# A change to a kernel

A Trainium2 kernel in Tile. Each change is traced through the code before it is run; then its result is given, and at the end why.

## The reference

~~~python
import numpy as np
def setup_inputs():
    batch, n_heads, seq, head_dim = 8, 12, 1024, 64
    return {
        "attn_weights": np.random.randn(batch, n_heads, seq, seq).astype(np.float32),
        "v": np.random.randn(batch, n_heads, seq, head_dim).astype(np.float32),
    }
def reference(attn_weights: np.ndarray, v: np.ndarray) -> np.ndarray:
    return np.einsum('bhqs,bhsd->bhqd', attn_weights, v).astype(np.float32)
import numpy as _np_drawn
_drawn = setup_inputs
def setup_inputs():
    _np_drawn.random.seed(5946337)
    return _drawn()
~~~

## The kernel

This version passes the check below.

~~~python
from contextlib import ExitStack
import concourse.bass as bass
import concourse.tile as tile
from concourse import bass_utils, mybir
from concourse.bass import ds, ts
from concourse._compat import with_exitstack
@with_exitstack
def kernel_body(
    ctx: ExitStack,
    tc: tile.TileContext,
    attn_weights: bass.AP,
    v: bass.AP,
    out: bass.AP,
):
    nc = tc.nc
    fp32 = mybir.dt.float32
    bf16 = mybir.dt.bfloat16
    PE, DVE, ACT = (getattr(mybir.EngineType, x) for x in ("PE", "DVE", "Activation"))
    B, H, Q, S = attn_weights.shape
    D = v.shape[-1]
    NH = B * H
    P = 128
    VH = 4
    VP = P // VH
    G = Q // VP // 2
    GH = G // 2
    HP = P // 2
    KW = S // (2 * P)
    SB = S // P
    VB = S // VP // SB
    NV = NH // VH
    NU = 2 * NV
    HELD_FROM = NV - 8
    BY_SYNC = NV - 4
    NO = 8 + 2
    V_SLOT = 4
    V_AT_ONCE = 4
    V_LOADS = {2: 2, **{q: V_AT_ONCE for q in range(V_AT_ONCE, NV, V_AT_ONCE)}}
    HALVED = NU - 2
    TOGETHER = 8
    BURSTS = {8: ((0, 8),), 16: ((8, 2), (10, 6))}
    def slot(q):
        return q % NO
    attn_q = attn_weights.rearrange("b (hq four) (p r) s -> (b hq) (four p) (r s)", four=VH, p=VP)
    out_q = out.rearrange("b (hq four) (p r) d -> (b hq) (four p) (r d)", four=VH, p=VP)
    out_h = out.rearrange("b h q d -> (b h) q d")
    def out_n(q, fours):
        return out_h[ds(q * VH, fours * VH)].rearrange(
            "(n four) (p r) d -> (four p) n (r d)", four=VH, p=VP
        )
    v_h = v.rearrange("b h q d -> (b h) q d")
    def v_n(q, fours):
        return v_h[ds(q * VH, fours * VH)].rearrange(
            "(n four) (p r) d -> (four p) n (r d)", four=VH, p=VP
        )
    def on_dve(g):
        return g % 8 in (0, 2, 4, 5, 7)
    def count_of(g):
        return sum(on_dve(x) == on_dve(g) for x in range(g + 1))
    PER_DVE = sum(on_dve(g) for g in range(G))
    PER_ACT = G - PER_DVE
    sem = tc.alloc_semaphore
    sb = lambda name, shape, dt: nc.alloc_sbuf_tensor(name, shape, dt).ap()
    ident = sb("ident", [P, P], fp32)
    spread = sb("spread", [P, VB, P], bf16)
    abf = [sb(f"abf{i}", [P, G, S], bf16) for i in range(2)]
    at = sb("at", [P, G, KW, P, 2], bf16)
    vr = sb("vr", [P, V_AT_ONCE, VB, SB * D], bf16)
    vbf = sb("vbf", [P, SB, VH, D], bf16)
    ot = sb("ot", [P, GH, P], fp32)
    osb = sb("osb", [P, NO, 2 * G, D], fp32)
    v32 = osb[:, ds(V_SLOT, 2)].rearrange("p n r d -> p n (r d)")
    bank = [nc.alloc_psum_tensor(f"bank{i}", [P, 512], fp32).ap() for i in range(8)]
    pt = [b.rearrange("p (k j) -> p k j", k=KW) for b in bank[:4]]
    po = bank[4:6]
    px = bank[6:8]
    s_abf = [sem(f"s_abf{i}") for i in range(2)]
    s_second = {n: sem(f"s_second{n}") for n in range(HALVED, NU)}
    s_v0, s_v = sem("s_v0"), sem("s_v")
    s_osb = sem("s_osb")
    s_held, s_end = sem("s_held"), sem("s_end")
    s_t = {True: sem("s_t_dve"), False: sem("s_t_act")}
    s_sp, s_m = sem("s_sp"), sem("s_m")
    s_back = sem("s_back")
    s_cp = [sem(f"s_cp{g}") for g in range(G - 4)]
    s_last, s_ot, s_vbf = sem("s_last"), sem("s_ot"), sem("s_vbf")
    s_out, s_fin = sem("s_out"), sem("s_fin")
    s_const, s_vr = sem("s_const"), sem("s_vr")
    s_half, s_free = sem("s_half"), sem("s_free")
    nc.sync.dma_start(out=v32[:, 0], in_=v_n(0, 1)[:, 0])
    with tc.tile_critical(sync_engine=mybir.EngineType.Pool, no_gpsimd_drain=True):
        pe = nc.tensor
        def transpose_g(a, g, n):
            if g >= 4:
                pe.wait_ge(s_cp[g - 4], n)
            words = a[:, g].bitcast(fp32).rearrange("p (c k) -> p k c", k=KW)
            for k in range(KW):
                last = pe.matmul(
                    out=pt[g % 4][:, k],
                    lhsT=words[:, k],
                    rhs=ident,
                    is_transpose=True,
                    start=(k == 0),
                    stop=(k == KW - 1),
                )
            last.then_inc(s_t[on_dve(g)])
        def spread_v(n, banks):
            for h, ps in enumerate(banks):
                rows = ds(h * VP, VP)
                for b in range(VB):
                    last = pe.matmul(
                        out=ps,
                        lhsT=spread[rows, b],
                        rhs=vr[rows, n, b],
                        start=(b == 0),
                        stop=(b == VB - 1),
                    )
                last.then_inc(s_sp)
        def transpose_back(parts=((0, 4, px[0]), (4, 4, px[1]))):
            for j0, jn, ps in parts:
                for j in range(jn):
                    last = pe.matmul(
                        out=ps[:, ds(j * P, P)],
                        lhsT=ot[:, j0 + j],
                        rhs=ident,
                        is_transpose=True,
                        start=(j == 0),
                        stop=(j == jn - 1),
                    )
                last.then_inc(s_back)
        def multiply(outs, h, half):
            n = 0
            for kw in range(KW):
                for par in range(2):
                    last = pe.matmul(
                        out=outs,
                        lhsT=vbf[:, 2 * kw + par, h],
                        rhs=at[:, ds(half * GH, GH), kw, ds(h * VP, VP), par],
                        start=(n == 0),
                        stop=(n == SB - 1),
                    )
                    n += 1
            return last
        def pe_unit(i, n, both, loaded, it):
            pe.wait_ge(*loaded)
            for g in range(G):
                if g == GH:
                    pe.wait_ge(s_half, n)
                transpose_g(abf[i], g, n)
            pe.wait_ge(s_ot, both)
            if i == 0:
                pe.wait_ge(s_vr, it)
                which = pe.snap((it - 1) % V_AT_ONCE)
                with pe.If(which > 1):
                    with pe.If(which > 2):
                        spread_v(3, po + px)
                    with pe.Else():
                        spread_v(2, po + px)
                with pe.Else():
                    with pe.If(which > 0):
                        spread_v(1, po + px)
                    with pe.Else():
                        spread_v(0, po + px)
                pe.wait_ge(s_vbf, it * 4)
            transpose_back()
            pe.wait_ge(s_last, both)
            for hp in range(2):
                for h in range(2):
                    for half in range(2):
                        outs = po[hp][ds(half * D, D), ds(h * GH * VP, GH * VP)]
                        last = multiply(outs, 2 * hp + h, half)
                last.then_inc(s_m)
        pe.wait_ge(s_const, 3 + VH)
        with nc.Fori(1, NV + 1, 1, engines=(PE,)) as it:
            loaded = pe.snap(it * 16)
            second = pe.snap(it * 2)
            first = pe.snap(second - 1)
            both = pe.snap(it * 4)
            pe_unit(0, first, pe.snap(both - 2), (s_abf[0], loaded), it)
            pe_unit(1, second, both, (s_abf[1], loaded), it)
        pe.wait_ge(s_ot, 2 * (NU + 1))
        transpose_back()
        def engine(dve):
            eng = nc.vector if dve else nc.scalar
            copy = nc.vector.tensor_copy if dve else nc.scalar.copy
            per = PER_DVE if dve else PER_ACT
            e = 0 if dve else 1
            def spread_copy(h, ps, count):
                eng.wait_ge(s_sp, count)
                copy(
                    out=vbf[:, :, h], in_=ps.rearrange("p (k d) -> p k d", k=SB)
                ).then_inc(s_vbf)
            def back_copy(rows, j0, jn, ps, count):
                eng.wait_ge(s_back, count)
                return copy(
                    out=rows.rearrange("p (half j) d -> p j half d", half=2)[:, ds(j0, jn)],
                    in_=ps[:, ds(0, jn * P)].rearrange("p (j half d) -> p j half d", half=2, d=D),
                )
            def rows_of(n):
                return osb[:, slot(n // 2), ds(n % 2 * G, G)]
            def back_copies(rows, count, free=None):
                if free is not None:
                    eng.wait_ge(s_free, free)
                for k in range(2):
                    last = back_copy(rows, 4 * k, 4, px[k], count + k + 1)
                last.then_inc(s_out)
            def copy_g(g, count):
                eng.wait_ge(s_t[dve], count)
                ins = copy(
                    out=at[:, g].rearrange("c k j two -> c (k j two)"),
                    in_=bank[g % 4].bitcast(bf16),
                )
                if g < G - 4:
                    ins.then_inc(s_cp[g])
                elif g == (G - 1 if dve else G - 2):
                    ins.then_inc(s_last)
            def product(count):
                eng.wait_ge(s_m, count)
                copy(
                    out=ot.rearrange("c j (h p) -> c h j p", h=VH)[:, ds(2 * e, 2)],
                    in_=po[e].rearrange("c (h j p) -> c h j p", h=2, j=GH),
                ).then_inc(s_ot)
            mine = [g for g in range(G) if on_dve(g) == dve]
            def unit(n, base, rows, free):
                of_t, of_sp, of_back, of_m = base
                for g in mine:
                    copy_g(g, of_t + (n * per + count_of(g)))
                if n % 2 == 0:
                    spread_copy(e, po[e], of_sp + (2 * n + e + 1))
                    spread_copy(2 + e, px[e], of_sp + (2 * n + e + 3))
                if not dve:
                    back_copies(rows, of_back + 2 * n, free)
                product(of_m + (2 * n + e + 1))
            un = 4
            with nc.Fori(1, NU // un + 1, 1, engines=(DVE if dve else ACT,)) as it:
                base = [eng.snap(it * (un * k) - un * k) for k in (per, 2, 2, 2)]
                if dve:
                    for n in range(un):
                        unit(n, base, None, None)
                else:
                    first = eng.snap((it * 2 - 2) % NO)
                    second = eng.snap((it * 2 - 1) % NO)
                    before = eng.snap((it * 2 + (NO - 3)) % NO)
                    free = eng.snap(it + 0)
                    for n, q in enumerate((before, first, first, second)):
                        rows = osb[:, ds(q, 1), ds((n - 1) % 2 * G, G)].rearrange(
                            "p one r d -> p (one r) d"
                        )
                        unit(n, base, rows, free if n == 1 else None)
            k = 1 - e
            back_copy(rows_of(NU - 1), 4 * k, 4, px[k], 2 * NU + k + 1).then_inc(s_fin)
        nc.vector.memset(ident, 0.0).then_inc(s_const)
        nc.vector.memset(spread, 0.0).then_inc(s_const)
        for h in range(2):
            nc.vector.memset(ot[:, :, ds(h * HP, HP)], 0.0).then_inc(s_ot)
        for half in range(2):
            last = nc.vector.tensor_copy(
                out=vr[:, 0, ds(half * (VB // 2), VB // 2)].rearrange("p b x -> p (b x)"),
                in_=v32[:, 0, ds(half * (SB * D * VB // 2), SB * D * VB // 2)],
            )
        last.then_inc(s_vr)
        engine(True)
        engine(False)
        nc.scalar.wait_ge(s_held, 16 * (BY_SYNC - HELD_FROM) // 2)
        pool = nc.gpsimd
        def load_attn(n):
            pieces = [(0, G)] if n < HALVED else [(0, GH), (GH, GH)]
            for g0, gn in pieces:
                pool.dma_start(
                    out=abf[n % 2][:, ds(g0, gn)].rearrange("p g s -> p (g s)"),
                    in_=attn_q[n // 2][:, ds((n % 2 * G + g0) * S, gn * S)],
                ).then_inc(s_abf[n % 2] if g0 == 0 else s_second[n], 16)
        def load_v(q, fours):
            pool.dma_start(
                out=vr[:, ds(q % V_AT_ONCE, fours)].rearrange("p n b x -> p n (b x)"),
                in_=v_n(q, fours),
            ).then_inc(s_v, 16)
        def store(q, fours, eng, done):
            eng.wait_ge(s_out, 2 * (q + fours) + 1)
            at_slot = osb[:, ds(slot(q), fours)].rearrange("p n r d -> p n (r d)")
            eng.dma_start(
                out=out_n(q, fours), in_=at_slot,
                **({"single_packet": True} if eng is pool and fours == 2 else {}),
            ).then_inc(done, 16)
        def store_2(q):
            store(q, 2, pool, s_held)
        load_attn(0)
        load_attn(1)
        tc.wait_critical_data_deps()
        pool.wait_ge(s_const, 2)
        pool.affine_select(
            out=ident,
            in_=ident,
            compare_op=mybir.AluOpType.not_equal,
            fill=1.0,
            base=0,
            pattern=[[-1, P]],
            channel_multiplier=1,
        ).then_inc(s_const)
        for h in range(VH):
            pool.wait_ge(s_const, h + 3)
            pool.affine_select(
                out=spread[ds(h * VP, VP)],
                in_=spread[ds(h * VP, VP)],
                compare_op=mybir.AluOpType.not_equal,
                fill=1.0,
                base=0,
                pattern=[[1, VB], [-1, P]],
                channel_multiplier=VB,
            ).then_inc(s_const)
        for n in range(NU - 2):
            q, i = n // 2, n % 2
            if i == 0 and q + 1 in V_LOADS:
                pool.wait_ge(s_sp, 4 * (q + 1))
                load_v(q + 1, V_LOADS[q + 1])
            pool.wait_ge(s_t[True], (n + 1) * PER_DVE)
            load_attn(n + 2)
            if n == 0:
                pool.wait_ge(s_v0, 16)
                pool.tensor_copy(
                    out=vr[:, 1].rearrange("p b x -> p (b x)"), in_=v32[:, 1]
                ).then_inc(s_vr)
            if i == 0 and q % TOGETHER == 0 and 0 < q <= HELD_FROM:
                for q0, fours in BURSTS[q]:
                    store(q0, fours, pool, s_osb)
        for q in range(HELD_FROM, BY_SYNC, 2):
            store_2(q)
        pool.drain()
        nc.sync.dma_start(out=v32[:, 1], in_=v_n(1, 1)[:, 0]).then_inc(s_v0, 16)
        nc.sync.sem_inc(s_free, NO // 2)
        nc.sync.sem_inc(s_half, HALVED)
        for k in range(1, NV // 2):
            if 2 * k in V_LOADS:
                nc.sync.wait_ge(s_v, 16 * (1 + list(V_LOADS).index(2 * k)))
                nc.sync.sem_inc(s_vr, V_LOADS[2 * k])
            stored = 2 * (k - 1)
            if stored % TOGETHER == 0 and 0 < stored <= HELD_FROM:
                nc.sync.wait_ge(s_osb, 16 * sum(len(BURSTS[x]) for x in BURSTS if x <= stored))
                nc.sync.sem_inc(s_free, TOGETHER // 2)
        for n in range(HALVED, NU):
            nc.sync.wait_ge(s_second[n], 16)
            nc.sync.sem_inc(s_half)
        nc.sync.wait_ge(s_osb, 16 * sum(len(x) for x in BURSTS.values()))
        store(NV - 4, 2, nc.sync, s_end)
        store(NV - 2, 1, nc.sync, s_end)
        nc.sync.wait_ge(s_fin, 2)
        nc.sync.wait_ge(s_out, NU)
        nc.sync.dma_start(
            out=out_q[NV - 1], in_=osb[:, slot(NV - 1)].rearrange("p r d -> p (r d)")
        ).then_inc(s_end, 16)
        landed = nc.scalar.alloc_register("landed")
        nc.scalar.reg_mov(landed, 16 * 3)
    tc.keep_in_program_order(nc.scalar.wait_ge(s_end, nc.scalar.snap(landed)))
    tc.keep_in_program_order(nc.scalar.sem_inc(s_end, 1))
_INS = ['attn_weights', 'v']
_OUTS = [((8, 12, 1024, 64), 'float32')]
def kernel(**inputs):
    import numpy as _np
    import concourse.bacc as _bacc
    import concourse.tile as _tile
    from concourse import mybir as _mybir
    from concourse.bass_utils import run_bass_kernel_spmd as _run
    nc = _bacc.Bacc("TRN2", target_bir_lowering=False, num_devices=1)
    arrays, args = {}, []
    for name in _INS:
        a = _np.ascontiguousarray(inputs[name])
        if a.dtype.kind in "iu":
            a = a.astype(_np.int64)
        arrays[f"in_{name}_dram"] = a
        args.append(nc.dram_tensor(f"in_{name}_dram", a.shape, _mybir.dt.from_np(a.dtype), kind="ExternalInput").ap())
    for i, (shape, dtype) in enumerate(_OUTS):
        dt = _mybir.dt.from_np(_np.dtype(dtype))
        args.append(nc.dram_tensor(f"out_{i}_dram", shape, dt, kind="ExternalOutput").ap())
    with _tile.TileContext(nc) as tc:
        kernel_body(tc, *args)
    r = _run(nc, [arrays], core_ids=[0])
    got = tuple(r.results[0][f"out_{i}_dram"] for i in range(len(_OUTS)))
    return got[0]
~~~

## The check

Each version is built for the chip and then run in the instruction-level simulator with its race detector on. The run must end, and the outputs must be finite and agree with the reference within bounds. A version can fail by a data race, a semaphore race, a deadlock, NaN or inf, wrong values, a read of memory that it has not written, or a refusal by the build. The simulator fills memory that was never written with NaN and refuses most reads of bytes that still belong to an earlier tile. Tile gives a tile its slot at its first write; tiles of one tag take their slots in the order in which the code first writes them, while other ready work may be reordered; a deadlock over slots is found when the kernel is built.

## Change 1, to the kernel above

~~~diff
--- before.py
+++ after.py
@@ -298,7 +298,6 @@
             channel_multiplier=1,
         ).then_inc(s_const)
         for h in range(VH):
-            pool.wait_ge(s_const, h + 3)
             pool.affine_select(
                 out=spread[ds(h * VP, VP)],
                 in_=spread[ds(h * VP, VP)],
~~~

### Trace

1. One hunk. It removes `pool.wait_ge(s_const, h + 3)` from the GpSimd loop over `h in range(VH)`. It touches the semaphore `s_const`, the SBUF tensor `spread` ([128, VB, 128] bf16, VB = 1024 // 32 // 8 = 4), and the order among five `affine_select` instructions on GpSimd. No shape, bank or index changes.

2. The increments of `s_const` are two from VectorE (`memset(ident, 0.0)`, then `memset(spread, 0.0)`), one from the `affine_select` on `ident`, and four from the selects on `spread`. The total is 7, which matches `pe.wait_ge(s_const, 3 + VH)` = 7. The waits that remain are `pool.wait_ge(s_const, 2)` and that PE wait. The removed waits had the values 3, 4, 5, 6 for h = 0..3. Each one held select h until the previous GpSimd select had completed.

3. Can anything now hang? No increment is removed, so 7 is still reached and PE starts. GpSimd has fewer waits than before, and no new cycle can form.

4. Is `spread` written before the selects read it? They run in place, `in_=spread[ds(h * VP, VP)]`. The first writer is `nc.vector.memset(spread, 0.0).then_inc(s_const)`. `pool.wait_ge(s_const, 2)` stands before all five selects. Until it passes, GpSimd has issued no increment of `s_const`, and PE never increments it. The value 2 can therefore come only from both memsets having completed. That line orders the memset of `spread` before every select, for h = 0 as much as for h = 3.

5. Does that wait hold the later selects too, now that only the `ident` select directly follows it? The Trainium skill, "PSUM — Partial Sum Buffer", gives the GpSimd queue as strict FIFO. A select on `spread` cannot start ahead of the `ident` select in front of it, and that one is held until the count is 2. The selects therefore start after both memsets have completed. Only start order is used here.

6. Do neighbouring GpSimd instructions touch the same bytes? The Trainium skill, "GPSIMD Engine Reference", warns that consecutive Pool instructions are no barrier between the Q7 cores, so an instruction that reads what another core wrote in the previous one needs a wait. The footprints are:
- `ident` select: tensor `ident`, partitions 0–127.
- h = 0: `spread`, partitions 0–31 (cores 0, 1).
- h = 1: partitions 32–63 (cores 2, 3).
- h = 2: partitions 64–95 (cores 4, 5).
- h = 3: partitions 96–127 (cores 6, 7).

Each select reads and writes only its own 32 partitions, 4 × 128 × 2 = 1024 bytes on each. `ident` is a separate allocation. No pair overlaps, so there is no read-after-write, write-after-read or write-after-write among the five, whichever finishes first.

7. What follows h = 3 on GpSimd? At n = 0, `q + 1` = 1 is not in `V_LOADS` (keys 2, 4, 8, …, 20), so the next line is `pool.wait_ge(s_t[True], PER_DVE)`. It needs PE transposes, which need `s_const` at 7. Every later GpSimd instruction (`load_attn(2)`, the copy into `vr[:, 1]`) therefore comes after all five selects have completed. None of them touches `spread` or `ident`.

8. Is any remaining wait met by a choice of increments? No semaphore wait now separates the five GpSimd selects. After the change nothing waits on 3 to 6. The wait for 2 precedes all five increments in GpSimd's own stream (steps 4 and 5), so only the two VectorE increments can meet it. The wait for 7 equals the full total and needs every increment. No line clears `s_const`. Both waits have one possible set of increments.

9. Are the consumers still safe? `ident` is read as `rhs=ident` in `transpose_g` and `transpose_back`, and `spread` as `lhsT=spread[rows, b]` in `spread_v`. All of them come after `pe.wait_ge(s_const, 7)`. Each increment is attached to its select by `then_inc`, so it fires on completion, and 7 means both constants are finished. The arguments of the selects are unchanged, so the values are the same.

10. The removed waits only chained five instructions on disjoint bytes. The riskiest access is the in-place read of `spread[ds(0, VP)]` at h = 0, whose nearest wait is gone. `pool.wait_ge(s_const, 2)` closes it, since only the two memsets can meet that count. The readers on PE are closed by `pe.wait_ge(s_const, 3 + VH)`. No data race, semaphore race or deadlock follows from the printed lines. The forecast is that this version passes.

Verdict before the run: it passes the check (chance of passing: 88 in 100).

### Result

The version failed with a data race.

~~~text
RaceCondition: Serialization hazard (Pool instruction with Q7 core 2 reading SBUF partitions 32-47 then Pool instruction with Q7 core 0 reading SBUF partitions 32-47): the earlier instruction is Pool instruction #8 and engine Pool is only synchronized with Pool instructions through #4 when the current instruction issues; two Q7 cores both reading, or both writing, the same 16 SBUF partitions at the same time can corrupt data and hang the Pool engine (seen on trn2 hardware). Make the Pool engine wait for the earlier instruction's completion before it issues the current one.
Earlier instruction:
I-831 :  PL TensorScalarAffineSelect out=[dt.float32@ident_set:[[128, 128], [1, 128]]] in=[R[Pool_val_1065353216_832], dt.float32@ident_set:[[128, 128], [1, 128]]] base=0 pattern=[[-1, 128]] channel_multiplier=1 compare_op=AluOpType.not_equal fill_value=nan  update:S[s_const]++1
Current instruction:
I-837 :  PL TensorScalarAffineSelect out=[dt.bfloat16@spread_set+16384:[[512, 32], [1, 512]]] in=[R[Pool_val_1065353216_838], dt.bfloat16@spread_set+16384:[[512, 32], [1, 512]]] base=0 pattern=[[1, 4], [-1, 128]] channel_multiplier=4 compare_op=AluOpType.not_equal fill_value=nan  update:S[s_const]++1
~~~

## Trying a fix

The earlier instruction is the select on `ident`, whose operand starts at partition 0, so core 2 serves partitions 32-47. The current one is the select on `spread` with h = 1. Its operand starts at partition 32, and Q7 cores are counted from there, so core 0 serves the same 32-47. Different tensors do not help: the hazard is over partitions. The removed `pool.wait_ge(s_const, h + 3)` had held each select until its predecessor completed. h = 2 and h = 3 clash with the `ident` select in the same way; h = 0 starts at 0 and does not. The four `spread` selects use disjoint partitions, so they need no order among themselves. A repair must supply completion of the `ident` select before h = 1. One wait for 3 in front of the loop covers every h, and only that select can bring the count from 2 to 3 there.

~~~diff
--- before.py
+++ after.py
@@ -298,4 +298,5 @@
             channel_multiplier=1,
         ).then_inc(s_const)
+        pool.wait_ge(s_const, 3)
         for h in range(VH):
             pool.affine_select(
~~~

The wait for 3 needs both memsets and the `ident` select, so all of core 2's work on 32-47 is over before h = 1 issues. The four later increments are ordered after this wait and cannot race with it, and the total stays 7 for PE. The remaining risk is a complaint about the unordered `spread` selects, but their partition ranges do not meet. That risk is small. Chance of passing: 94 in 100.

The patched version passed the check.

The run confirms that one completion wait for 3 is enough for the check and that the four `spread` selects need no order among themselves; the patched version was not run on a chip. It cures the fault and keeps three of the four removals. It orders slightly more than needed: h = 0 also waits, though the same cores serve its partitions in the `ident` select. The printed code shows no other place to mend.

## Why change 1 failed

The rule comes from the message: two Q7 cores must not both read, or both write, the same 16 SBUF partitions at once, even in different tensors. Before the change the h = 0 wait, for 3, protected these selects. The Trainium skill, "GPSIMD Engine Reference", agrees that cores run ahead; the message reports corruption and hangs on trn2. Whether the cores meet depends on timing, and the failing version was not run on a chip.

The trace in hindsight. Step 6 went wrong twice. It wrote "h = 1: partitions 32–63 (cores 2, 3)", taking the core from the absolute partition instead of counting from the operand's start. Its cores for h = 2 and h = 3 are wrong in the same way. It then closed on "No pair overlaps", assuming that only shared bytes matter. Its own list shows `ident` on 0–127 sharing partitions with every `spread` slice.

Step 2 stated correctly that each removed wait "held select h until the previous GpSimd select had completed". A chain of waits between selects on disjoint bytes had no purpose under a byte rule. That called for asking what else they share, and `spread[ds(h * VP, VP)]` starting at 32, 64 and 96 was the visible difference. The patched version shows that only the first wait of the chain, the one for 3, was needed to pass.

Step 10 named h = 0 as the riskiest access, but the reported pair is `ident` with h = 1. Its conclusion that no data race follows was false, because it rested on step 6's disjoint bytes. The counts of `s_const` (total 7) hold.

To carry over. When a wait between GpSimd instructions is removed, compare their partition ranges and start partitions as well as their bytes. A 128-partition select and a later select that starts at partition 32 can put two Q7 cores on the same 16 partitions, even in different tensors, and need a completion wait or an explicit drain between them.
